# A change to a kernel

A Trainium2 kernel in Tile. Each change is traced through the code before it is run; then its result is given, and at the end why.

## The inputs

From the reference program:

~~~python
D_MODEL = 1024
BATCH = 1
SEQ = 2048
DEPTH = 1
ATTN_HEADS = 8
KV_HEADS = 2
Q_PER_KV = ATTN_HEADS // KV_HEADS
HEAD_DIM = 64
D_ATTN = ATTN_HEADS * HEAD_DIM
D_KV = KV_HEADS * HEAD_DIM
WINDOW = 128
BLOCK = 128
NUM_BUCKETS = 32
MAX_DISTANCE = 128
D_SSM = 512
SSM_GROUP = 16
N_SSM_GROUPS = D_SSM // SSM_GROUP
SSM_STATE = 64
N_DIRS = 2
N_BRANCHES = 2
EPS = 1e-6
NEG_INF = -1e30
D_IN = D_ATTN + 2 * D_KV + D_ATTN + 2 * D_SSM + N_BRANCHES * D_MODEL
SPLITS = (D_ATTN,
          D_ATTN + D_KV,
          D_ATTN + 2 * D_KV,
          2 * D_ATTN + 2 * D_KV,
          2 * D_ATTN + 2 * D_KV + D_SSM,
          2 * D_ATTN + 2 * D_KV + 2 * D_SSM)
kernel_name = "hybrid_gated_swa_s5_block"
_drawn_inputs = setup_inputs
def setup_inputs(seed: int = 0) -> dict:
    key = jax.random.key(seed)
    ks = jax.random.split(key, 24)
    nrm = lambda k, shape, scale: jax.random.normal(k, shape, jnp.float32) * scale
    L, G, P, C = DEPTH, N_SSM_GROUPS, SSM_STATE, SSM_GROUP
    a_im_init = math.pi * jnp.arange(P, dtype=jnp.float32)
    return {
        "x": nrm(ks[0], (BATCH, SEQ, D_MODEL), 1.0),
        "norm_gain": 1.0 + nrm(ks[1], (L, D_MODEL), 0.02),
        "w_in": nrm(ks[2], (L, D_MODEL, D_IN), D_MODEL ** -0.5),
        "b_gate": nrm(ks[3], (L, N_BRANCHES * D_MODEL), 0.02),
        "attn_sink": nrm(ks[4], (L, ATTN_HEADS), 0.5),
        "rel_bias_table": nrm(ks[5], (NUM_BUCKETS, ATTN_HEADS), 0.5),
        "ssm_a_re": -0.5 + nrm(ks[6], (L, N_DIRS, G, P), 0.01),
        "ssm_a_im": a_im_init + nrm(ks[7], (L, N_DIRS, G, P), 0.01),
        "ssm_log_dt": jax.random.uniform(ks[8], (L, N_DIRS, G), jnp.float32,
                                         math.log(1e-3), math.log(1e-1)),
        "ssm_b_re": nrm(ks[9], (L, N_DIRS, G, P, C), (2 * C) ** -0.5),
        "ssm_b_im": nrm(ks[10], (L, N_DIRS, G, P, C), (2 * C) ** -0.5),
        "ssm_c_re": nrm(ks[11], (L, N_DIRS, G, C, P), (2 * P) ** -0.5),
        "ssm_c_im": nrm(ks[12], (L, N_DIRS, G, C, P), (2 * P) ** -0.5),
        "ssm_d": nrm(ks[13], (L, D_SSM), 1.0),
        "w_glu": nrm(ks[14], (L, D_SSM, D_SSM), D_SSM ** -0.5),
        "b_glu": nrm(ks[15], (L, D_SSM), 0.02),
        "w_branch_attn": nrm(ks[16], (L, D_ATTN, D_MODEL), D_ATTN ** -0.5),
        "w_branch_ssm": nrm(ks[17], (L, D_SSM, D_MODEL), D_SSM ** -0.5),
        "w_out": nrm(ks[18], (L, D_MODEL, D_MODEL), D_MODEL ** -0.5),
        "final_norm_gain": 1.0 + nrm(ks[19], (D_MODEL,), 0.02),
    }
def setup_inputs(seed=0):
    import zlib
    import numpy as np
    out = dict(_drawn_inputs(seed))
    spreads = {}
    factors = {'norm_gain': 8.0,
     'b_gate': 21.74,
     'attn_sink': 8.0,
     'rel_bias_table': 3.25,
     'ssm_a_re': 64.0,
     'ssm_a_im': 46.2,
     'ssm_log_dt': 46.528,
     'ssm_b_re': 64.0,
     'ssm_b_im': 64.0,
     'ssm_c_re': 64.0,
     'ssm_c_im': 63.936,
     'b_glu': 40.097,
     'final_norm_gain': 8.044}
    for name, (base, spread) in spreads.items():
        noise = np.random.default_rng([zlib.crc32(name.encode()), seed]).standard_normal(out[name].shape)
        drawn = base * np.exp(spread * noise) if base else spread * noise
        out[name] = __import__('jax').numpy.asarray(drawn.astype(out[name].dtype))
    for name, factor in factors.items():
        out[name] = (out[name] * factor).astype(out[name].dtype)
    return out
~~~

## The kernel

This version passes the check below. Parts that the changes do not touch are left out, as marked.

~~~python
from contextlib import ExitStack
import concourse.bass as bass
import concourse.tile as tile
from concourse import mybir
from concourse._compat import with_exitstack
F32 = mybir.dt.float32
F32R = mybir.dt.float32r
I32 = mybir.dt.int32
BF16 = mybir.dt.bfloat16
AF = mybir.ActivationFunctionType
ALU = mybir.AluOpType
AX = mybir.AxisListType
PSUM = bass.MemoryType.PSUM
DRAM = bass.MemoryType.DRAM
S = 2048
D = 1024
KD = 8
BLK = 512
NBLK = 4
COL_Q, COL_K, COL_V, COL_ZA, COL_U, COL_ZS, COL_G = 0, 512, 640, 768, 1280, 1792, 2304
G, P, C, T = 32, 64, 16, 8
M = S // T
GB = 4
RATE1 = 1.336
RATEP = 2.2
RATE2 = 1.237
RATE3 = 1.499
WLAG = 2
WOP = 1
GELU_Q = 0.044715 ** 0.5
LAG = 3
# ... lines 32 to 41 left out
):
    nc = tc.nc
    V, A, Q, PE = nc.vector, nc.scalar, nc.gpsimd, nc.tensor
# ... lines 45 to 47 left out
    dram = ctx.enter_context(tc.tile_pool(name="dram", bufs=1, space=DRAM))
    def scratch(name, shape):
        if dbg and name in dbg:
            return dbg[name]
        return dram.tile(shape, F32, name=name)
# ... lines 53 to 62 left out
    bS = scratch("bS", [8, 512])
    zS = scratch("zS", [G // GB, 128, 15 * C])
    hS = scratch("hS", [2, 128, KD, BLK])
    const = ctx.enter_context(tc.tile_pool(name="const", bufs=1))
    wp = ctx.enter_context(tc.tile_pool(name="wp", bufs=1))
    h_pool = ctx.enter_context(ExitStack())
    stg = h_pool.enter_context(tc.tile_pool(name="stg", bufs=4))
    ps = ctx.enter_context(tc.tile_pool(name="ps", bufs=1, space=PSUM))
    PSB = {"pj": 3, "s1": 2, "s2": 2, "s3": 1}
    def bank(tag):
        return ps.tile([128, 512], F32, tag=tag, name=tag, bufs=PSB[tag])
    stores = []
    def store(dst, src):
        stores.append((1, dst, src))
    def flush(all_=False):
        keep = []
        for n, d, s in stores:
            if n <= 0 or all_:
                A.dma_start(out=d, in_=s)
            else:
                keep.append((n - 1, d, s))
        stores[:] = keep
    HALF = "half"
    sides = []
    laters = []
    def later(n, f):
        laters.append((n, f))
    def tick():
        flush()
        due = [f for n, f in laters if n <= 1]
        laters[:] = [(n - 1, f) for n, f in laters if n > 1]
        for f in due:
            f()
        turn()
    def turn():
        for sd in sides:
            if sd["done"]:
                continue
            sd["credit"] += 0.5 * sd["rate"]
            while sd["credit"] > 0.0:
                try:
                    sd["credit"] -= 0.5 if next(sd["gen"]) is HALF else 1.0
                except StopIteration:
                    sd["done"] = True
                    break
    def add_side(gen, rate=1.0):
        sd = {"gen": gen, "rate": rate, "credit": 0.0, "done": False}
        sides.append(sd)
        return sd
    def tick_side(sd):
        next(sd["gen"], None)
    def drain(sd):
        while not sd["done"]:
            tick()
    wraw = {}
    def load_w(key, src, kt, cols, tag="raw", bufs=2):
        r = wp.tile([128, KD, 128], F32, tag=tag, name="raw", bufs=bufs)
        v = r.rearrange("p k c -> p (k c)")[:, 0:kt * cols].rearrange("p (k c) -> p k c", k=kt)
        nc.sync.dma_start(out=v, in_=src.rearrange("(k p) c -> p k c", p=128))
        wraw[key] = v
    def low_part(eng, lo, r, hi):
        n = lo.shape[1]
        step = max(1, n // 4) if eng is Q else n
        for k in range(0, n, step):
            ks = slice(k, k + step)
            eng.tensor_tensor(lo[:, ks], r[:, ks], hi[:, ks].bitcast(F32), ALU.subtract)
    def split_w(key, kt, cols, tag="w", bufs=3, eng=Q):
        r = wraw.pop(key)
        res = []
        for nm in ("h", "l"):
            t = wp.tile([128, KD, 128], F32R, tag=tag + nm, name=tag + nm, bufs=bufs)
            res.append(t.rearrange("p k c -> p (k c)")[:, 0:kt * cols].rearrange("p (k c) -> p k c", k=kt))
        A.activation(res[0], r, AF.Copy)
        low_part(eng, res[1], r, res[0])
        return res
# ... lines 138 to 140 left out
    def wload_to(i):
        while wpos["load"] <= min(i, len(witems) - 1):
            r = wp.tile([128, KD, 128], F32, tag="raw", name="raw", bufs=2)
# ... lines 144 to 171 left out
    def wnext(ahead=1):
        wahead(1 + ahead)
        return wsplit.pop(0)
    def wahead(n):
        while len(wsplit) < n and wpos["split"] < len(witems):
            wsplit_next()
    def wpre():
        wload_to(1)
        wsplit_next()
    def mm3(pt, w, r, kt, start=True, stop=True):
        for k in range(kt):
            PE.matmul(pt, w[0][:, k], r[0][:, k], start=start and k == 0, stop=False)
            PE.matmul(pt, w[0][:, k], r[1][:, k], start=False, stop=False)
            PE.matmul(pt, w[1][:, k], r[0][:, k], start=False, stop=stop and k == kt - 1)
            if k == 3 and kt == KD:
                tick()
            elif k % 4 == 1:
                turn()
    ident = const.tile([128, 128], F32, name="ident")
    A.dma_start(out=ident, in_=c_ident)
    mhalf = const.tile([128, 4], F32, name="mhalf")
    V.memset(mhalf, -0.5)
    ngain = const.tile([128, KD], F32, name="ngain")
    A.dma_start(out=ngain, in_=norm_gain[0].rearrange("(k p) -> p k", p=128))
    hp = h_pool.enter_context(tc.tile_pool(name="hp", bufs=2))
    hblk = {}
    xt = {}
    def load_x(pool, b, tiles=range(4)):
        for i in tiles:
            t = pool.tile([128, D], F32, tag="x", name="x", bufs=8)
            nc.sync.dma_start(out=t, in_=x[b * BLK + i * 128:b * BLK + (i + 1) * 128, :])
            xt[b, i] = t
    def square(pool, b, i, ss):
        junk = pool.tile([128, D], BF16, tag="junk", name="junk", bufs=1)
        A.activation(junk, xt[b, i], AF.Square, accum_out=ss[:, i:i + 1])
    def stat(ss, rs, sl):
        V.tensor_scalar(rs[:, sl], ss[:, sl], 1.0 / D, 1e-6, ALU.mult, ALU.add)
        Q.tensor_tensor(rs[:, sl], rs[:, sl], mhalf[:, sl], ALU.pow)
    def make_h(pool, b):
        ss = pool.tile([128, 4], F32, tag="ss", name="ss", bufs=2)
        rs = pool.tile([128, 4], F32, tag="rs", name="rs", bufs=2)
# ... lines 213 to 219 left out
        for _ in range(3):
            yield
        hh = hp.tile([128, KD, BLK], F32R, tag="hh", name="hh")
        hl = hp.tile([128, KD, BLK], F32R, tag="hl", name="hl")
# ... lines 224 to 233 left out
    bg2 = const.tile([128, 16], F32, name="bg2")
    def load_bg2():
        A.dma_start(out=bg2, in_=b_gate[0].rearrange("(k p) -> p k", p=128))
        Q.tensor_scalar(bg2, bg2, 0.5, 1.0, ALU.mult, ALU.mult)
    def proj(kind, e, b, w):
        pt = bank("pj")
        mm3(pt, w, hblk[b], KD)
        evac(kind, e, b, pt)
    def start(pool, keys, wsplit, wt):
        ss = pool.tile([128, 4], F32, tag="ss", name="ss", bufs=2)
        rs = pool.tile([128, 4], F32, tag="rs", name="rs", bufs=2)
        def sq(i):
            square(pool, 0, i, ss)
            stat(ss, rs, slice(i, i + 1))
        def scale(i):
            V.tensor_scalar_mul(xt[0, i], xt[0, i], rs[:, i:i + 1])
# ... lines 250 to 254 left out
        hh = hp.tile([128, KD, BLK], F32R, tag="hh", name="hh")
        hl = hp.tile([128, KD, BLK], F32R, tag="hl", name="hl")
        hblk[0] = (hh, hl)
        pts = [bank("pj") for _ in keys]
        HB = BLK // 2
        def hk(k, c):
            pt = bank(("s1", "s2")[k % 2])[:, 0:HB]
            for i in range(2):
                PE.transpose(pt[:, i * 128:(i + 1) * 128], xt[0, c * 2 + i][:, k * 128:(k + 1) * 128], ident)
            cs = slice(c * HB, (c + 1) * HB)
            A.activation(hh[:, k, cs], pt, AF.Copy, scale=ngain[:, k:k + 1])
            V.scalar_tensor_tensor(hl[:, k, cs], pt, ngain[:, k:k + 1], hh[:, k, cs].bitcast(F32), ALU.mult, ALU.subtract)
        def mm(i, c, k, wi, hi):
            cs = slice(c * HB, (c + 1) * HB)
            PE.matmul(
                pts[i][:, cs], wt[keys[i]][wi][:, k], hblk[0][hi][:, k, cs], start=k == 0 and wi == 0 and hi == 0,
                stop=k == KD - 1 and wi == 1,
            )
# ... lines 273 to 311 left out
    def evac(kind, e, b, pt):
        tok = slice(b * BLK, (b + 1) * BLK)
        st = stg.tile([128, BLK], F32, tag="st", name="st")
# ... lines 315 to 322 left out
        elif kind == "v":
            A.activation(st, pt, AF.Copy)
            def flip():
                p2 = bank("s2")
                for i in range(4):
                    PE.transpose(p2[:, i * 128:(i + 1) * 128], st[:, i * 128:(i + 1) * 128], ident)
                s2 = stg.tile([128, BLK], F32, tag="st", name="st")
                A.activation(s2, p2, AF.Copy)
                store(vS[tok, :].rearrange("(a p) c -> p a c", p=128), s2.rearrange("p (a c) -> p a c", a=4))
# ... lines 332 to 335 left out
        elif kind in ("za", "zs"):
            th = stg.tile([128, BLK], F32, tag="th", name="th", bufs=2)
            A.activation(th, pt, AF.Tanh, scale=0.5)
            V.scalar_tensor_tensor(st, th, 1.0, pt, ALU.add, ALU.mult)
            store((zaS if kind == "za" else zsS)[row, tok], st)
        else:
            A.activation(st, pt, AF.Tanh, scale=0.5, bias=bg2[:, e:e + 1])
            store(gS[row, tok], st)
        tick()
    BASE = {"q": COL_Q, "k": COL_K, "v": COL_V, "za": COL_ZA, "u": COL_U, "zs": COL_ZS, "g": COL_G}
    def wcols(kind, e):
        c0 = BASE[kind] + e * 128
        return w_in[:, c0:c0 + 128]
    prm_pool = ctx.enter_context(ExitStack())
    prm = prm_pool.enter_context(tc.tile_pool(name="prm", bufs=1))
    wi_re = prm.tile([128, G, T], F32, name="wi_re")
    wi_im = prm.tile([128, G, T], F32, name="wi_im")
    wo_re = prm.tile([128, G, T], F32, name="wo_re")
    wo_im = prm.tile([128, G, T], F32, name="wo_im")
    rho = prm.tile([128, G], F32, name="rho")
    el_re = prm.tile([128, G, 16], F32, name="el_re")
    el_im = prm.tile([128, G, 16], F32, name="el_im")
    eh_re = prm.tile([128, G, 8], F32, name="eh_re")
    eh_im = prm.tile([128, G, 8], F32, name="eh_im")
    bx_re = prm.tile([128, G + 1, C], F32, name="bx_re")
    bx_im = prm.tile([128, G + 1, C], F32, name="bx_im")
    bb_re, bb_im = bx_re[:, 0:G], bx_im[:, 0:G]
    cc_re = prm.tile([128, G, C], F32, name="cc_re")
    cc_im = prm.tile([128, G, C], F32, name="cc_im")
    dd = prm.tile([128, G // GB], F32, name="dd")
    eye = prm.tile([128, C], F32, name="eye")
    class Later:
        def __init__(self):
            self.ops = []
        def __getattr__(self, name):
            return lambda *a, **k: self.ops.append(lambda: getattr(nc.vector, name)(*a, **k))
    def ssm_params(pool):
        n_ = [0]
        def sm(shape=(128, G), dt=F32):
            n_[0] += 1
            return pool.tile(list(shape), dt, name=f"sm{n_[0]}")
# ... lines 377 to 387 left out
        craw = {}
        for i, src in enumerate((ssm_c_re, ssm_c_im)):
            craw[i] = sm((128, 4, 128))
            for d in range(2):
# ... lines 392 to 397 left out
        for t in (bx_re, bx_im):
            Q.memset(t[:, G:], 0.0)
        for g in range(GB):
            nc.sync.dma_start(out=dd[g * 32:g * 32 + C], in_=ssm_d[0].rearrange("(i g c) -> g c i", g=GB, c=C)[g])
        yield 0.5
        pt = bank("s2")
# ... lines 404 to 408 left out
        nc.vector.tensor_copy(ld, pt[:, 64:96])
        for i, dst in enumerate((cc_re, cc_im)):
            pt = bank("s2")
            for a in range(4):
# ... lines 413 to 415 left out
        V = Later()
        def tt(o, a, b, op):
            V.tensor_tensor(o, a, b, op)
            return o
        def ts(o, a, s1, s2, o1, o2):
            if s2 is None:
                V.tensor_scalar(o, a, s1, None, o1)
            else:
                V.tensor_scalar(o, a, s1, s2, o1, o2)
            return o
        def stt(o, a, s, b, o1, o2):
            V.scalar_tensor_tensor(o, a, s, b, o1, o2)
            return o
        MAGIC = 12582912.0
        def rnd(a, mul):
            o = ts(sm(), a, mul, MAGIC, ALU.mult, ALU.add)
            return ts(o, o, MAGIC, None, ALU.subtract, None)
        def horner(z, cs):
            o = ts(sm(), z, cs[0], cs[1], ALU.mult, ALU.add)
            for c_ in cs[2:]:
                tt(o, o, z, ALU.mult)
                ts(o, o, c_, None, ALU.add, None)
            return o
# ... lines 439 to 501 left out
        def cmul(or_, oi_, a, b):
            tt(t1, a[0], b[0], ALU.mult)
            tt(t2, a[1], b[1], ALU.mult)
            t3 = n3
            t4 = n4
            tt(t3, a[0], b[1], ALU.mult)
            tt(t4, a[1], b[0], ALU.mult)
            tt(or_, t1, t2, ALU.subtract)
            tt(oi_, t3, t4, ALU.add)
# ... lines 511 to 520 left out
        tb = [pool.tile([128, G, C], F32, tag=f"tb{i}", name=f"tb{i}") for i in range(4)]
# ... lines 522 to 526 left out
        tt(tb[3], bb_im, crb, ALU.mult)
        tt(bb_re, tb[0], tb[1], ALU.subtract)
        tt(bb_im, tb[2], tb[3], ALU.add)
        e8 = ts(sm(), xr, 8.0, None, ALU.mult, None)
# ... lines 531 to 537 left out
        for _ in range(2):
            cmul(cs, sn, w, w)
        lo = lambda i: (el_re[:, :, i], el_im[:, :, i])
        hi = lambda i: (eh_re[:, :, i], eh_im[:, :, i])
        cmul(*lo(1), w, w)
        def powers(re, im, n):
            m = 2
            while m < n:
                a = (re[:, :, m // 2], im[:, :, m // 2])
                cmul(re[:, :, m], im[:, :, m], a, a)
                k = m - 1
                x_ = [t[:, :, 1:m] for t in (re, im)]
                y_ = [t[:, :, m:m + 1].to_broadcast([128, G, k]) for t in (re, im)]
                t_ = [t[:, :, 0:k] for t in tb]
                tt(t_[0], x_[0], y_[0], ALU.mult)
                tt(t_[1], x_[1], y_[1], ALU.mult)
                tt(t_[2], x_[0], y_[1], ALU.mult)
                tt(t_[3], x_[1], y_[0], ALU.mult)
                tt(re[:, :, m + 1:2 * m], t_[0], t_[1], ALU.subtract)
                tt(im[:, :, m + 1:2 * m], t_[2], t_[3], ALU.add)
                m *= 2
        def unit(re, im, n):
            a, b = tb[0][:, :, 0:n], tb[1][:, :, 0:n]
            tt(a, re, re, ALU.mult)
            tt(b, im, im, ALU.mult)
            tt(a, a, b, ALU.add)
            ts(a, a, -0.5, 1.5, ALU.mult, ALU.add)
            tt(re, re, a, ALU.mult)
            tt(im, im, a, ALU.mult)
# ... lines 567 to 571 left out
        unit(eh_re, eh_im, 8)
        for n, op in enumerate(V.ops):
            op()
            if n % 6 == 5:
                yield
    def ssm(pool):
        f, b_ = slice(0, 64), slice(64, 128)
        st = {}
        raw_u = {}
        NB = G // GB
        sh = [128, GB, T, C]
        def bc(t, i, wide):
            return t[:, i * GB:(i + 1) * GB].unsqueeze(3 if wide else 2).to_broadcast(sh)
        def product(o, p, q, eng):
            for n, (a, b, c, d, op) in enumerate(
                ((p[0], q[0], p[1], q[1], ALU.subtract), (p[0], q[1], p[1], q[0], ALU.add))
            ):
                for g in range(0, o[n].shape[1], 2 if eng is Q else GB):
                    if eng is Q:
                        gs = slice(g, g + 2)
                        tmp = [pool.tile([128, 2, T, C], F32, tag=f"t{m}", name=f"t{m}") for m in range(2)]
                    else:
                        gs = slice(0, GB)
                        r = rtile().rearrange("p g r m -> p g (r m)")
                        tmp = [r[:, m].rearrange("p (g j c) -> p g j c", g=GB, c=C) for m in range(2)]
                    eng.tensor_tensor(tmp[0], a[:, gs], b[:, gs], ALU.mult)
                    eng.tensor_tensor(tmp[1], c[:, gs], d[:, gs], ALU.mult)
                    eng.tensor_tensor(o[n][:, gs], tmp[0], tmp[1], op)
        def rtile():
            return pool.tile([128, 2, 2, M], F32, tag="rt", name="rt")
        def table(o, i, p_re, p_im, q_re, q_im, eng):
            pr, pi, qr, qi = bc(p_re, i, 1), bc(p_im, i, 1), bc(q_re, i, 0), bc(q_im, i, 0)
            product(o, (pr, pi), (qr, qi), eng)
        def prep_w(i, eng=Q):
            o = [pool.tile(sh, F32, tag=f"wt{n}", name=f"wt{n}") for n in range(2)]
            st[i] = {"wt": o}
            table(o, i, wi_re, wi_im, bb_re, bb_im, eng)
        def prep_o(i, eng=Q):
            raw_o[i] = [pool.tile(sh, F32, tag=f"wo{n}", name=f"wo{n}") for n in range(2)]
            table(raw_o[i], i, wo_re, wo_im, cc_re, cc_im, eng)
        def prep_e(i, half):
            e = [pool.tile([128, 2, M], F32, tag=t, name=t, bufs=2) for t in ("ec", "es")]
            g = slice(i * GB + half * 2, i * GB + half * 2 + 2)
            fs = [128, 2, 8, 16]
            p = [t[:, g].unsqueeze(3).to_broadcast(fs) for t in (eh_re, eh_im)]
            q = [t[:, g].unsqueeze(2).to_broadcast(fs) for t in (el_re, el_im)]
            product([t[:, :, 127:255].rearrange("p g (a b) -> p g a b", b=16) for t in e], p, q, Q)
            ph[i, half] = e
        def mirror_e(i, half):
            for n, t in enumerate(ph[i, half]):
                A.activation(t[:, :, 126::-1], t[:, :, 128:255], AF.Copy, scale=1.0 - 2.0 * n)
        def parts(hi, lo, raw):
            A.activation(hi, raw, AF.Copy)
            V.tensor_tensor(lo, raw, hi.bitcast(F32), ALU.subtract)
            return hi, lo
        def split_o(i):
            st[i]["ws"] = [
                parts(*(pool.tile(sh, F32R, tag=f"ws{n}{t}", name=f"ws{n}{t}") for t in "hl"), r)
                for n, r in enumerate(raw_o.pop(i))
            ]
        def sign_o(i):
            wo = raw_o[i]
            A.activation(wo[1], wo[1], AF.Copy, scale=-1.0)
            ncc = pool.tile([128, GB, C], F32, tag="ncc", name="ncc")
            A.activation(ncc, cc_im[:, i * GB:(i + 1) * GB], AF.Copy, scale=-1.0)
            st[i]["ncc"] = ncc
        def chan(t, g):
            return bass.AP(tensor=t.tensor, offset=t.offset + g * C * T * M, ap=[[M, T], [T * M, C], [1, M]])
        def load_u(i, half):
            lo = pool.tile([128, 2, M], F32R, tag=f"U{half}l", name=f"U{half}l", bufs=2)
            raw = lo.bitcast(F32)
            for j in range(2):
                A.dma_start(out=raw[:, j], in_=chan(uS, i * GB + half * 2 + j))
            raw_u[i, half] = lo, raw
        def split_u(i, half):
            hi = pool.tile([128, 2, M], F32R, tag=f"U{half}h", name=f"U{half}h", bufs=2)
            st[i].setdefault("U", []).append(parts(hi, *raw_u.pop((i, half))))
        def split_m(i):
            st[i]["M"] = parts(pool.tile([128, GB, 128], F32R, tag="Mh", name="Mh"), *st[i].pop("m"))
        def mats(i):
            s = st[i]
            wt = s["wt"]
            W = s["W"] = [pool.tile([128, 2, GB, 128], F32R, tag=t, name=t) for t in ("Wh", "Wl")]
            def low(n, pt):
                wh, wl = (t[:, n].rearrange("p g c -> p (g c)") for t in W)
                V.tensor_tensor(wl, pt, wh.bitcast(F32), ALU.subtract)
            last = None
            for n in range(2):
                pt = bank("s2")
                for g in range(GB):
                    PE.transpose(pt[:, g * 128:(g + 1) * 128], wt[n][:, g].rearrange("p j c -> p (j c)"), ident)
                if n == 1:
                    low(0, last)
                A.activation(W[0][:, n].rearrange("p g c -> p (g c)"), pt, AF.Copy)
                last = pt
                yield
            low(1, last)
        def zmat(i):
            g0 = i * GB
            s = st[i]
            sign_o(i)
            yield
            wo = raw_o[i]
            Z = pool.tile([128, 15 * C], F32, tag="Z", name="Z")
            pf, pb = bank("s2"), bank("s2")
            def two(t, g):
                return t[:, g0 + g:g0 + g + 2].rearrange("p g c -> p (g c)")
            for d, pt, o0, c0 in ((f, pf, 16, 0), (b_, pb, 0, 16)):
                for n, bt in enumerate((bx_re, bx_im)):
                    for g in range(GB):
                        PE.matmul(
                            pt[g * 32:(g + 1) * 32, o0:o0 + 112], two(bt, g)[d],
                            wo[n][:, g].rearrange("p j c -> p (j c)")[d, c0:c0 + 112], start=n == 0, stop=n == 1,
                        )
                yield
            for n, (bt, ct) in enumerate(((bx_re, cc_re[:, g0:g0 + GB]), (bx_im, s["ncc"]))):
                for g in range(GB):
                    PE.matmul(pf[g * 32:(g + 1) * 32, 0:16], two(bt, g), ct[:, g], start=n == 0, stop=n == 1)
            V.tensor_copy(Z[:, 0:112], pb[:, 0:112])
            V.tensor_copy(Z[:, 112:240], pf[:, 0:128])
            V.scalar_tensor_tensor(Z[:, 112:128], eye, dd[:, i:i + 1], Z[:, 112:128], ALU.mult, ALU.add)
            s["z"] = Z
        def load_m(i):
            lo = pool.tile([128, GB, 128], F32R, tag="Ml", name="Ml")
            raw = lo.bitcast(F32)
            for g in range(GB):
                A.dma_start(
                    out=raw[:, g],
                    in_=bass.AP(
                        tensor=zS.tensor, offset=zS.offset + (i * 128 + g * 32) * 15 * C,
                        ap=[[C, T], [15 * C, C], [1, 128]],
                    ),
                )
            st[i]["m"] = (lo, raw)
        def inject(i, g):
            s = st[i]
            if g % 2 == 0:
                X = pool.tile([128, 2, 2, M], F32, tag="X", name="X", bufs=3)
                s.setdefault("X", {})[g // 2] = X
                V.memset(X[:, :, :, 0:1], 0.0)
            X = s["X"][g // 2][:, g % 2]
            pt = bank("s1").rearrange("p (r m) -> p r m", r=2)
            for n in range(2):
                for m, (a, b) in enumerate(((0, 0), (0, 1), (1, 0))):
                    PE.matmul(pt[:, n], s["W"][a][:, n, g], s["U"][g // 2][b][:, g % 2], start=m == 0, stop=m == 2)
            A.activation(X[f, :, 1:M], pt[f, :, 0:M - 1], AF.Copy)
            A.activation(X[b_, :, 1:M], pt[b_, :, M - 1:0:-1], AF.Copy)
        def rotate(i, half, back):
            X = st[i]["X"][half][:, :, :, 1:M]
            c, s_ = (t[:, :, 0:M - 1].unsqueeze(2).to_broadcast([128, 2, 2, M - 1]) for t in ph[i, half])
            t = rtile()[:, :, :, 1:M]
            V.tensor_tensor(t, X[:, :, ::-1], s_, ALU.mult)
            V.tensor_tensor(X, X, c, ALU.mult)
            for r in range(2):
                V.tensor_tensor(X[:, :, r], X[:, :, r], t[:, :, r], ALU.add if r == back else ALU.subtract)
        def scan(i, half):
            X = st[i]["X"][half]
            for j in range(2):
                g = i * GB + half * 2 + j
                for r in range(2):
                    v = X[:, j, r, 1:M]
                    V.tensor_tensor_scan(v, rho[:, g:g + 1].to_broadcast([128, M - 1]), v, 0.0, ALU.mult, ALU.add)
        def high_h(i, half):
            X = st[i]["X"][half]
            H = [pool.tile([128, 2, 2, M], F32R, tag=t, name=t) for t in ("Hh", "Hl")]
            st[i]["H"] = H, ((f, X[f]), (b_, X[b_, :, :, ::-1]))
            for rows, xv in st[i]["H"][1]:
                A.activation(H[0][rows], xv, AF.Copy)
        def low_h(i):
            H, xs = st[i]["H"]
            for rows, xv in xs:
                V.tensor_tensor(H[1][rows], xv, H[0][rows].bitcast(F32), ALU.subtract)
        def emit(i, half):
            s = st[i]
            H = s["H"][0]
            pt = bank("s1")
            for j in range(2):
                g = half * 2 + j
                o = pt[:, j * M:(j + 1) * M]
                for m, (a, b) in enumerate(((0, 0), (0, 1), (1, 0))):
                    PE.matmul(o, s["M"][a][:, g], s["U"][half][b][:, j], start=m == 0, stop=False)
                for n in range(2):
                    for m, (a, b) in enumerate(((0, 0), (0, 1), (1, 0))):
                        w = s["ws"][n][a][:, g].rearrange("p j c -> p (j c)")
                        PE.matmul(o, w, H[b][:, j, n], start=False, stop=n == 1 and m == 2)
                if j == 0:
                    yield
            Y = stg.tile([128, BLK], F32, tag="st", name="Y")
            A.activation(Y, pt, AF.Copy)
            for j in range(2):
                store(chan(yS, i * GB + half * 2 + j), Y[:, j * M:(j + 1) * M])
        def frame(i, zs):
            nx = i + 1 if i + 1 < NB else None
            nn = i + 2 if i + 2 < NB else None
            ms = mats(nx) if nx else None
            inject(i, 0)
            next(zs)
            yield
            inject(i, 1)
            next(zs, None)
            yield
            rotate(i, 0, 0)
            A.dma_start(out=zS[i], in_=st[i].pop("z"))
            inject(i, 2)
            yield
            scan(i, 0)
            inject(i, 3)
            yield
            rotate(i, 0, 1)
            load_m(i)
            if nx:
                next(ms)
            yield
            if nx:
                prep_e(nx, 0)
                next(ms)
            yield
            if nx:
                next(ms, None)
            if nn:
                prep_w(nn)
            split_o(i)
            yield
            split_m(i)
            high_h(i, 0)
            yield
            low_h(i)
            rotate(i, 1, 0)
            yield
            scan(i, 1)
            yield
            rotate(i, 1, 1)
            if nx:
                prep_e(nx, 1)
            yield
            yield from emit(i, 0)
            yield
            high_h(i, 1)
            yield
            low_h(i)
            if nx:
                mirror_e(nx, 0)
            yield
            if nx:
                prep_o(nx, V)
                split_u(nx, 0)
            yield
            yield from emit(i, 1)
            if nx:
                split_u(nx, 1)
                mirror_e(nx, 1)
                if nn:
                    load_u(nn, 0)
                    load_u(nn, 1)
                zn = zmat(nx)
                next(zn)
                yield
                next(zn)
                nz.append(zn)
                yield
            st.pop(i)
        raw_o, ph, nz = {}, {}, []
        load_u(0, 0)
        load_u(0, 1)
        prep_w(0, V)
        prep_e(0, 0)
        prep_e(0, 1)
        yield
        prep_o(0, V)
        yield
        yield from mats(0)
        split_u(0, 0)
        split_u(0, 1)
        zn = zmat(0)
        next(zn)
        mirror_e(0, 0)
        mirror_e(0, 1)
        yield
        next(zn)
        nz.append(zn)
        load_u(1, 0)
        load_u(1, 1)
        prep_w(1)
        yield
        for i in range(NB):
            yield from frame(i, nz.pop())
    def bias_vectors(pool):
        bv = pool.tile([8, 512], F32, tag="tb0", name="bv")
        oh = pool.tile([32, 512], F32, tag="tb1", name="oh")
        tab = pool.tile([32, 8], F32, name="tab")
        mk = pool.tile([8, 512], F32, tag="tb2", name="mk")
        A.dma_start(out=oh, in_=c_bucket)
        A.dma_start(out=mk, in_=c_mask)
        A.dma_start(out=tab, in_=rel_bias_table)
        def mm():
            pt = bank("s2")
            PE.matmul(pt[0:8], tab, oh, start=True, stop=True)
            V.tensor_tensor(bv, pt[0:8], mk, ALU.add)
        later(8, mm)
        later(10, lambda: A.dma_start(out=bS, in_=bv))
    def attention(pool, order):
        bias = pool.tile([128, 8, 384], F32, name="bias", tag="bias", bufs=1)
        nsk = pool.tile([128, 8], F32, tag="nsk", name="nsk", bufs=1)
        sk = pool.tile([128, 8], F32, tag="sk", name="sk", bufs=1)
        A.dma_start(out=sk, in_=attn_sink.partition_broadcast(128))
        V.tensor_scalar(nsk, sk, -1.0, None, ALU.mult)
        A.dma_start(out=bias, in_=bass.AP(tensor=bS.tensor, offset=bS.offset, ap=[[1, 128], [512, 8], [1, 384]]))
        kst = pool.tile([128, 2, 2, S], F32R, tag="kst", name="kst", bufs=1)
        vst = pool.tile([128, S // 128, 2, 128], F32R, tag="vst", name="vst", bufs=1)
        kv = {}
        def kv_load(n):
            tok = slice(n * 512, (n + 1) * 512)
            r = pool.tile([128, 4, 384], F32, tag="p", name="kvr", bufs=2).rearrange("p h c -> p (h c)")
            kr = r[:, 0:1024].rearrange("p (h t) -> p h t", h=2)
            vr = r[:, 1024:1536].rearrange("p (a h c) -> p a h c", a=4, h=2)
            A.dma_start(out=kr[0:64], in_=kS[:, tok].rearrange("(h p) t -> p h t", p=64))
            A.dma_start(out=vr, in_=vS[tok].rearrange("(a p) (h c) -> p a h c", p=128, h=2))
            kv[n] = (kr, vr)
        kv_load(3)
        kv_load(2)
        for _ in range(4):
            yield
        for n in range(3, -1, -1):
            tok = slice(n * 512, (n + 1) * 512)
            kr, vr = kv.pop(n)
            ka, kb = kst[:, 0, :, tok], kst[:, 1, :, tok]
            vh = vst[:, n * 4:(n + 1) * 4, :, 0:64]
# ... lines 899 to 901 left out
            A.activation(vh, vr, AF.Copy)
            V.tensor_tensor(ka[64:128], kr[0:64], ka[0:64].bitcast(F32), ALU.subtract)
            V.tensor_tensor(kb[0:64], kr[0:64], ka[0:64].bitcast(F32), ALU.subtract)
            V.tensor_tensor(vst[:, n * 4:(n + 1) * 4, :, 64:128], vr, vh.bitcast(F32), ALU.subtract)
            yield
            yield
# ... lines 908 to 911 left out
        def load(u):
            n, kv = u
            qr = pool.tile([64, 4, 128], F32, tag="qr", name="qr", bufs=2)
            A.dma_start(
                out=qr, in_=qS[kv * 256:(kv + 1) * 256, n * 128:(n + 1) * 128].rearrange("(h p) t -> p h t", p=64)
            )
            st[u] = dict(qr=qr)
        def loadz(u):
            n, kv = u
            za = pool.tile([128, 2, 128], F32, tag="za", name="za", bufs=2)
            A.dma_start(
                out=za, in_=zaS[kv * 256:(kv + 1) * 256, n * 128:(n + 1) * 128].rearrange("(h p) t -> p h t", p=128)
            )
            st[u]["za"] = za
        def qsplit(u):
            s = st[u]
            qs = pool.tile([128, 4, 128], F32R, tag="qs", name="qs", bufs=2)
            A.activation(qs[0:64], s["qr"], AF.Copy)
            V.tensor_tensor(qs[64:128], s["qr"], qs[0:64].bitcast(F32), ALU.subtract)
            s["qs"] = qs
            n, kv = u
            k0, k1 = max(n - 1, 0), min(n + 2, S // 128)
            s["k"] = (k0, k1)
            s["w"] = (k1 - k0) * 128
            s["p"] = pool.tile([128, 4, 384], F32, tag="p", name="p", bufs=2)
            s["sml"] = pool.tile([128, 8, 4], F32, tag="sml", name="sml", bufs=3)
# ... lines 938 to 965 left out
        def norm(u, half):
            s = st[u]
            w, p = s["w"], s["p"]
            hs = slice(half * 2, half * 2 + 2)
            mx, nm, es, den, rec = (s["sml"][:, i, hs] for i in range(5))
            V.tensor_tensor(den, den, es, ALU.add)
            V.reciprocal(rec, den)
            for j in range(2):
                h = half * 2 + j
                V.tensor_scalar_mul(p[:, h, 0:w], p[:, h, 0:w], rec[:, j:j + 1])
        def trans(u, i):
            s = st[u]
            if i >= s["k"][1] - s["k"][0]:
                return
            pt = bank("s2")
            for h in range(4):
                PE.transpose(pt[:, h * 128:(h + 1) * 128], s["p"][:, h, i * 128:(i + 1) * 128], ident)
            ph = pool.tile([128, 512], F32R, tag="ph", name="ph", bufs=3)
            pl = pool.tile([128, 512], F32R, tag="pl", name="pl", bufs=3)
            A.activation(ph, pt, AF.Copy)
            s[i] = (ph, pl)
            return lambda: V.tensor_tensor(pl, pt, ph.bitcast(F32), ALU.subtract)
        def values(u, i):
            n, kv = u
            s = st[u]
            nk = s["k"][1] - s["k"][0]
            if i >= nk:
                return
            if i == 0:
                s["po"] = bank("s3")
            for r, t in enumerate(s[i]):
                PE.matmul(
                    s["po"], vst[:, s["k"][0] + i, kv], t, start=i == 0 and r == 0, stop=i == nk - 1 and r == 1
                )
        def gather(u):
            po = st[u]["po"]
            st[u]["up"] = up = pool.tile([64, 4, 128], F32, tag="up", name="up", bufs=1)
            A.activation(up, po[64:128].rearrange("p (h t) -> p h t", h=4), AF.Copy)
        def result(u):
            n, kv = u
            s = st.pop(u)
            po, up = s["po"], s["up"]
            ob = pool.tile([128, 2, 128], F32, tag="ob", name="ob", bufs=2)
            pv = po[0:64].rearrange("p (h t) -> p h t", h=4)
            for par in range(2):
                V.tensor_tensor(ob[par * 64:(par + 1) * 64], pv[:, par::2], up[:, par::2], ALU.add)
            V.scalar_tensor_tensor(ob, ob, 0.5, s["za"], ALU.mult, ALU.mult)
            late.append((aS[kv * 256:(kv + 1) * 256, n * 128:(n + 1) * 128].rearrange("(h p) t -> p h t", p=128), ob))
        def put():
            if late:
                d_, o_ = late.pop()
                A.dma_start(out=d_, in_=o_)
        while "q1" not in ready:
            yield
        NU = len(order)
# ... lines 1021 to 1026 left out
        def unit(i):
            return order[i] if 0 <= i < NU else None
# ... lines 1029 to 1071 left out
    with tc.manual_schedule():
# ... lines 1073 to 1075 left out
        BO = (2, 3, 1, 0)
        wo = {}
        def wo_load(n, k, r):
            nc.sync.dma_start(
                out=r, in_=w_out[0, k * 128:(k + 2) * 128, n * BLK:(n + 1) * BLK].rearrange("(k p) c -> p k c", p=128)
            )
        def h_split(b, k, r):
            if k == 0:
                hblk[b] = [hp.tile([128, KD, BLK], F32R, tag=t, name=t) for t in ("hh", "hl")]
            hh, hl = hblk[b]
            ks = slice(k, k + 2)
            A.activation(hh[:, ks], r, AF.Copy)
            for j in range(2):
                for c in range(2):
                    cs = slice(c * 256, (c + 1) * 256)
                    Q.tensor_tensor(hl[:, k + j, cs], r[:, j, cs], hh[:, k + j, cs].bitcast(F32), ALU.subtract)
        def wo_split(n, k, r, eng):
            if (0, n) not in wo:
                wo[0, n] = hp.tile([128, KD, BLK], F32R, tag="hh", name="woh")
                wo[1, n] = hp.tile([128, KD, BLK], F32R, tag="hl", name="wol")
# ... lines 1096 to 1121 left out
        xp = s1.enter_context(tc.tile_pool(name="xp", bufs=1))
        wI = s1.enter_context(tc.tile_pool(name="wI", bufs=1))
        s2 = ExitStack()
        hx = s2.enter_context(tc.tile_pool(name="hx", bufs=1))
        wlist = [("u", 0), ("u", 1), ("u", 2), ("u", 3), ("k", 0), ("v", 0)]
        wt = {}
        def wsplit1(key):
            if len(wt) < 3:
                wt[key] = split_w(key, KD, 128)
                return
            r = wraw.pop(key)
            th = wI.tile([128, KD, 128], F32R, name=f"wh{key[0]}{key[1]}")
            tl = wI.tile([128, KD, 128], F32R, name=f"wl{key[0]}{key[1]}")
            A.activation(th, r, AF.Copy)
            low_part(Q, tl, r, th)
            wt[key] = (th, tl)
        def spill(b, k):
            ks = slice(k, k + 2)
            t = hx.tile([128, 2, BLK], F32, tag="hx", name="hx", bufs=2)
            for j in range(2):
                for c in range(2):
                    cs = slice(c * 256, (c + 1) * 256)
                    hi, lo = (hblk[b][n][:, k + j, cs].bitcast(F32) for n in range(2))
                    Q.tensor_tensor(t[:, j, cs], hi, lo, ALU.add)
            store(hS[b, :, ks], t)
# ... lines 1147 to 1150 left out
        for b in range(NBLK):
            gen = None
            for i, key in enumerate(wlist):
# ... lines 1154 to 1161 left out
                if b == 2 and i == 1:
                    s2.close()
                    spool = s1.enter_context(tc.tile_pool(name="spool", bufs=1))
# ... lines 1165 to 1194 left out
        def chain():
            with tc.tile_pool(name="sp", bufs=1) as sp:
                yield from ssm(sp)
            prm_pool.close()
            with tc.tile_pool(name="ap", bufs=1) as ap:
                yield from attention(ap, order)
            open_final()
            yield from gelu_prep(BO[0], 0)
            yield from attn_prep(BO[0], 0)
            load_zs(BO[0], 0)
            load_zs(BO[0], 1)
        GC = 0.7978845608028654
        fin = {}
        def open_final():
            fp = fin["fp"] = ctx.enter_context(tc.tile_pool(name="fp", bufs=1))
            bgl = fin["bgl"] = fp.tile([128, 4], F32, name="bgl")
            A.dma_start(out=bgl, in_=b_glu[0].rearrange("(k p) -> p k", p=128))
            V.tensor_scalar(bgl, bgl, 0.5, None, ALU.mult)
            fg = fin["fg"] = fp.tile([128, D], F32, name="fg")
            A.dma_start(out=fg, in_=final_norm_gain.partition_broadcast(128))
        def ftile(shape, dt, tag, name, bufs=1):
            return fin["fp"].tile(shape, dt, tag=tag, name=name, bufs=bufs)
        def gtile(name):
            return stg.tile([128, BLK], F32, tag="st", name=name)
        def ttile(name):
            return stg.tile([128, BLK], F32, tag="th", name=name, bufs=2)
# ... lines 1221 to 1225 left out
            def ld(e):
                t = ftile([128, D], F32, "xr", "yt", 3)
                y = t[:, 0:BLK].rearrange("p (j m) -> p j m", j=T)
                A.dma_start(out=y, in_=yS[e * 128:(e + 1) * 128, :, b * 64:(b + 1) * 64])
                ta = t[:, BLK:D]
                tl[e] = (y.rearrange("p j m -> p m j"), ta, ta.rearrange("p (m j) -> p m j", j=T))
            def g0(e):
                yv, ta, tav = tl[e]
                A.activation(tav, yv, AF.Square, scale=GELU_Q)
            def g1(e):
                yv, ta, tav = tl[e]
                V.scalar_tensor_tensor(tav, tav, 1.0, yv, ALU.add, ALU.mult)
            def g2(e):
                yv, ta, tav = tl[e]
                A.activation(ta, ta, AF.Tanh, scale=GC)
            def g3(e):
                yv, ta, tav = tl[e]
                V.scalar_tensor_tensor(tav, tav, 1.0, yv, ALU.add, ALU.mult)
                A.activation(gh[:, e], ta, AF.Copy)
            def g4(e):
                yv, ta, tav = tl.pop(e)
                V.tensor_tensor(gl[:, e], ta, gh[:, e].bitcast(F32), ALU.subtract)
            def g12(e):
                g1(e)
                g2(e)
# ... lines 1251 to 1268 left out
            def ld(e):
                ar[e] = gtile("ar")
                A.dma_start(out=ar[e], in_=aS[e * 128:(e + 1) * 128, tok])
# ... lines 1272 to 1285 left out
        def load_zs(b, e):
            zst[b, e] = gtile("zs")
            A.dma_start(out=zst[b, e], in_=zsS[e * 128:(e + 1) * 128, b * BLK:(b + 1) * BLK])
        def load_gt(b, e):
            gts[b, e] = []
            for n in range(2):
                gt = gtile("gt")
                A.dma_start(out=gt, in_=gS[n * D + e * 128:n * D + (e + 1) * 128, b * BLK:(b + 1) * BLK])
                gts[b, e].append(gt)
# ... lines 1295 to 1344 left out
                    def low(e=e, r=m):
                        V.scalar_tensor_tensor(ml[e], r, 0.5, mh[e].bitcast(F32), ALU.mult, ALU.subtract)
# ... lines 1347 to 1361 left out
        def load_xr(b, t, q=None):
            r0 = b * BLK + t * 128
            xrs[b, t] = ftile([128, D], F32, "xr", "xr", 3)
            (q or nc.sync).dma_start(out=xrs[b, t], in_=x[r0:r0 + 128, :])
# ... lines 1366 to 1410 left out
            def f1():
                jk = ttile("jk").bitcast(BF16)
                A.activation(jk, xr, AF.Square, accum_out=sm[:, 0:1])
            def f2():
                V.tensor_scalar(sm[:, 1:2], sm[:, 0:1], 1.0 / D, 1e-6, ALU.mult, ALU.add)
                Q.tensor_tensor(sm[:, 1:2], sm[:, 1:2], mhalf[:, 0:1], ALU.pow)
            def f3():
                V.scalar_tensor_tensor(xr, xr, sm[:, 1:2], fin["fg"], ALU.mult, ALU.mult)
            def f4():
                A.dma_start(out=out[r0:r0 + 128, :], in_=xr)
# ... lines 1421 to 1474 left out
_INS = ['x', 'norm_gain', 'w_in', 'b_gate', 'attn_sink', 'rel_bias_table', 'ssm_a_re', 'ssm_a_im',
        'ssm_log_dt', 'ssm_b_re', 'ssm_b_im', 'ssm_c_re', 'ssm_c_im', 'ssm_d', 'w_glu', 'b_glu',
        'w_branch_attn', 'w_branch_ssm', 'w_out', 'final_norm_gain']
_OUTS = [((1, 2048, 1024), 'float32')]
def _consts():
# ... lines 1480 to 1491 left out
    return [("c_ident", ident), ("c_bucket", bucket), ("c_mask", mask), ("c_eye", _np.tile(ident[:16, :16], (8, 1)))]
def kernel(**inputs):
# ... lines 1494 to 1500 left out
    for name, a in [(n, _np.ascontiguousarray(inputs[n])) for n in _INS] + _consts():
        arrays[f"in_{name}_dram"] = a
        args.append(nc.dram_tensor(f"in_{name}_dram", a.shape, _mybir.dt.from_np(a.dtype), kind="ExternalInput").ap())
    for i, (shape, dtype) in enumerate(_OUTS):
        dt = _mybir.dt.from_np(_np.dtype(dtype))
        args.append(nc.dram_tensor(f"out_{i}_dram", shape, dt, kind="ExternalOutput").ap())
# ... lines 1507 to 1512 left out
~~~

## The check

Each version is built for the chip and then run in the instruction-level simulator with its race detector on. The run must end, and the outputs must be finite and agree with the reference within bounds. A version can fail by a data race, a semaphore race, a deadlock, NaN or inf, wrong values, a read of memory that it has not written, or a refusal by the build. The simulator fills memory that was never written with NaN and refuses most reads of bytes that still belong to an earlier tile. Tile gives a tile its slot at its first write; tiles of one tag take their slots in the order in which the code first writes them, while other ready work may be reordered; a deadlock over slots is found when the kernel is built.

## Change 1, to the kernel above

~~~diff
--- before.py
+++ after.py
@@ -22,7 +22,7 @@
 M = S // T
 GB = 4
 RATE1 = 1.336
-RATEP = 2.2
+RATEP = 2.6
 RATE2 = 1.237
 RATE3 = 1.499
 WLAG = 2
@@ -399,7 +399,8 @@
             Q.memset(t[:, G:], 0.0)
         for g in range(GB):
             nc.sync.dma_start(out=dd[g * 32:g * 32 + C], in_=ssm_d[0].rearrange("(i g c) -> g c i", g=GB, c=C)[g])
-        yield 0.5
+        for _ in range(9):
+            yield
         pt = bank("s2")
         for i in range(3):
             PE.transpose(pt[:, i * 32:(i + 1) * 32], raw[:, i], ident[0:32, 0:32])
@@ -582,21 +583,33 @@
         sh = [128, GB, T, C]
         def bc(t, i, wide):
             return t[:, i * GB:(i + 1) * GB].unsqueeze(3 if wide else 2).to_broadcast(sh)
+        work = []
         def product(o, p, q, eng):
-            for n, (a, b, c, d, op) in enumerate(
-                ((p[0], q[0], p[1], q[1], ALU.subtract), (p[0], q[1], p[1], q[0], ALU.add))
-            ):
-                for g in range(0, o[n].shape[1], 2 if eng is Q else GB):
+            def part(n, a, b, c, d, op, gs):
+                if eng is Q:
+                    tmp = [pool.tile([128, 2, T, C], F32, tag=f"t{m}", name=f"t{m}") for m in range(2)]
+                else:
+                    r = rtile().rearrange("p g r m -> p g (r m)")
+                    tmp = [r[:, m].rearrange("p (g j c) -> p g j c", g=GB, c=C) for m in range(2)]
+                eng.tensor_tensor(tmp[0], a[:, gs], b[:, gs], ALU.mult)
+                eng.tensor_tensor(tmp[1], c[:, gs], d[:, gs], ALU.mult)
+                eng.tensor_tensor(o[n][:, gs], tmp[0], tmp[1], op)
+            for n, x_ in enumerate(((p[0], q[0], p[1], q[1], ALU.subtract), (p[0], q[1], p[1], q[0], ALU.add))):
+                w = 2 if eng is Q else GB
+                for g in range(0, o[n].shape[1], w):
                     if eng is Q:
-                        gs = slice(g, g + 2)
-                        tmp = [pool.tile([128, 2, T, C], F32, tag=f"t{m}", name=f"t{m}") for m in range(2)]
+                        work.append(lambda n=n, x_=x_, g=g: part(n, *x_, slice(g, g + w)))
                     else:
-                        gs = slice(0, GB)
-                        r = rtile().rearrange("p g r m -> p g (r m)")
-                        tmp = [r[:, m].rearrange("p (g j c) -> p g j c", g=GB, c=C) for m in range(2)]
-                    eng.tensor_tensor(tmp[0], a[:, gs], b[:, gs], ALU.mult)
-                    eng.tensor_tensor(tmp[1], c[:, gs], d[:, gs], ALU.mult)
-                    eng.tensor_tensor(o[n][:, gs], tmp[0], tmp[1], op)
+                        part(n, *x_, slice(g, g + w))
+        def drain_work():
+            while work:
+                work.pop(0)()
+        count = [0]
+        def slot():
+            count[0] += 1
+            if work and (count[0] % 2 == 0 or len(work) > 3):
+                work.pop(0)()
+            yield
         def rtile():
             return pool.tile([128, 2, 2, M], F32, tag="rt", name="rt")
         def table(o, i, p_re, p_im, q_re, q_im, eng):
@@ -687,8 +700,8 @@
             for n, (bt, ct) in enumerate(((bx_re, cc_re[:, g0:g0 + GB]), (bx_im, s["ncc"]))):
                 for g in range(GB):
                     PE.matmul(pf[g * 32:(g + 1) * 32, 0:16], two(bt, g), ct[:, g], start=n == 0, stop=n == 1)
-            V.tensor_copy(Z[:, 0:112], pb[:, 0:112])
-            V.tensor_copy(Z[:, 112:240], pf[:, 0:128])
+            A.activation(Z[:, 0:112], pb[:, 0:112], AF.Copy)
+            A.activation(Z[:, 112:240], pf[:, 0:128], AF.Copy)
             V.scalar_tensor_tensor(Z[:, 112:128], eye, dd[:, i:i + 1], Z[:, 112:128], ALU.mult, ALU.add)
             s["z"] = Z
         def load_m(i):
@@ -760,101 +773,98 @@
             A.activation(Y, pt, AF.Copy)
             for j in range(2):
                 store(chan(yS, i * GB + half * 2 + j), Y[:, j * M:(j + 1) * M])
-        def frame(i, zs):
+        def frame(i):
             nx = i + 1 if i + 1 < NB else None
             nn = i + 2 if i + 2 < NB else None
             ms = mats(nx) if nx else None
+            zs = zmat(i)
             inject(i, 0)
+            yield from slot()
             next(zs)
-            yield
             inject(i, 1)
+            yield from slot()
+            rotate(i, 0, 0)
+            next(zs)
+            inject(i, 2)
+            yield from slot()
+            scan(i, 0)
+            next(zs)
+            inject(i, 3)
+            if i > 0:
+                mirror_e(i, 1)
+            yield from slot()
             next(zs, None)
-            yield
-            rotate(i, 0, 0)
+            rotate(i, 0, 1)
+            if nx:
+                prep_e(nx, 0)
+            yield from slot()
             A.dma_start(out=zS[i], in_=st[i].pop("z"))
-            inject(i, 2)
-            yield
-            scan(i, 0)
-            inject(i, 3)
-            yield
-            rotate(i, 0, 1)
-            load_m(i)
             if nx:
                 next(ms)
-            yield
+            yield from slot()
             if nx:
-                prep_e(nx, 0)
                 next(ms)
-            yield
+            split_o(i)
+            yield from slot()
+            load_m(i)
+            high_h(i, 0)
             if nx:
                 next(ms, None)
             if nn:
                 prep_w(nn)
-            split_o(i)
-            yield
-            split_m(i)
-            high_h(i, 0)
-            yield
+            yield from slot()
             low_h(i)
             rotate(i, 1, 0)
-            yield
+            yield from slot()
+            split_m(i)
             scan(i, 1)
-            yield
+            yield from slot()
             rotate(i, 1, 1)
             if nx:
                 prep_e(nx, 1)
-            yield
+            yield from slot()
+            yield from slot()
             yield from emit(i, 0)
-            yield
+            yield from slot()
             high_h(i, 1)
-            yield
+            yield from slot()
             low_h(i)
             if nx:
                 mirror_e(nx, 0)
-            yield
+            yield from slot()
             if nx:
                 prep_o(nx, V)
                 split_u(nx, 0)
-            yield
+            yield from slot()
             yield from emit(i, 1)
             if nx:
                 split_u(nx, 1)
-                mirror_e(nx, 1)
-                if nn:
-                    load_u(nn, 0)
-                    load_u(nn, 1)
-                zn = zmat(nx)
-                next(zn)
-                yield
-                next(zn)
-                nz.append(zn)
-                yield
+            if nn:
+                load_u(nn, 0)
+                load_u(nn, 1)
             st.pop(i)
-        raw_o, ph, nz = {}, {}, []
+            yield from slot()
+        raw_o, ph = {}, {}
         load_u(0, 0)
         load_u(0, 1)
         prep_w(0, V)
         prep_e(0, 0)
         prep_e(0, 1)
+        drain_work()
         yield
         prep_o(0, V)
         yield
         yield from mats(0)
         split_u(0, 0)
         split_u(0, 1)
-        zn = zmat(0)
-        next(zn)
         mirror_e(0, 0)
         mirror_e(0, 1)
-        yield
-        next(zn)
-        nz.append(zn)
         load_u(1, 0)
         load_u(1, 1)
         prep_w(1)
         yield
         for i in range(NB):
-            yield from frame(i, nz.pop())
+            yield from frame(i)
     def bias_vectors(pool):
         bv = pool.tile([8, 512], F32, tag="tb0", name="bv")
         oh = pool.tile([32, 512], F32, tag="tb1", name="oh")
~~~

### Trace

1. Hunks in diff order.
- `RATEP` goes from 2.2 to 2.6, presumably the pace of the `ssm_params` side.
- `ssm_params`: one `yield 0.5` becomes nine plain yields before `pt = bank("s2")`.
- `product`: Pool (`Q`) parts become lambdas in `work`; `V` parts still run at once. `drain_work` and `slot` are new. Tags `t0`, `t1`, `rt`, `ec`, `es`, `wt0`, `wt1` are touched.
- `zmat`: two PSUM to `Z` copies move from `V` to `A`.
- `frame`: `zmat(i)` now starts inside frame i; `mirror_e(i, 1)`, `prep_e(nx, 0)`, the zS write, `load_m`, `split_o`, `split_m` move; yields become `slot()`.
- Prologue: `drain_work()` is added, the `zmat(0)` steps and one yield removed.

2. `ssm_params`. `turn` subtracts 0.5 only for `HALF`, so it would charge `yield 0.5` 1, like a plain yield, and the replacement costs 8 more. With N yields in the operation loop, the side took (N+1)/2.2 units of pace and now takes (N+9)/2.6, equal at N = 43. The true N and the launch and closing lines (1165 to 1194) are left out. No buffer is held across the nine yields except the raw loads, whose readers come later either way. The `s2` bank is allocated after them.

3. The lambdas. `lambda n=n, x_=x_, g=g: part(n, *x_, slice(g, g + w))` binds the loop variables. `w` is free, but it is 2 for every Q call and each `product` call has its own frame. For `prep_w`, `shape[1]` is 4: four parts, in order (n0,g0), (n0,g2), (n1,g0), (n1,g2). For `prep_e` it is 2: two parts, n0 and n1. Temporaries are [128,2,8,16], which matches [128,2,8,16] in `prep_e` and the two-group slices in `prep_w`. Operands are SBUF only, so Pool may take them.

4. Prologue. `prep_w(0, V)` writes at once. `prep_e(0, 0)` and `prep_e(0, 1)` queue four parts and `drain_work()` runs them before `mirror_e(0, ...)`. `mats(0)` finishes reading `wt` before `prep_w(1)` queues four. The loop starts with `work` = 4, count = 0.

5. Question: does `mats(1)` read `wt` before Pool wrote it? Frame 0: slot 1 (count 1, length 4 > 3) pops n0g0, leaving 3. Slot 2 pops n0g2, leaving 2. Slot 3 pops nothing. Slot 4 pops n1g0, leaving 1. `prep_e(1, 0)` makes 3; slot 5 is odd and 3 is not > 3, so no pop. The first `next(ms)` transposes only `wt[0]`, whose two parts are written. Slot 6 pops n1g2. The second `next(ms)` transposes `wt[1]`, now complete. The margin is one slot, but every byte is written.

6. Rest of frame 0. Two e(1,0) parts remain; `prep_w(2)` makes 6. Slots 8 and 9 pop both e(1,0) parts, slots 10, 11, 12 pop three w(2) parts (`prep_e(1, 1)` having added 2 before slot 11), slot 14 the fourth, slot 16 e(1,1) n0. Slots 13, 15, 17 pop nothing. `mirror_e(1, 0)` stands before slot 15, after both its parts. One part, e(1,1) n1, survives the frame.

7. A frame has 17 slots, so parity flips. Frame 1: slot 1 is count 18 and pops the leftover, before `mirror_e(i, 1)`, which stands just before slot 4. `prep_e(2, 0)` is popped at slots 5 and 7. w(3) goes at 8, 9, 11, 13; e(2,1) at 15 and 17. `mirror_e(2, 0)` is safe and the queue is empty. `mats(2)` reads w(2), complete since frame 0.

8. Frame 2 (counts 35 to 51): e(3,0) goes at slots 6 and 8, w(4) at 9, 10, 11, 12, e(3,1) at 14 and 16. Queue empty. Frames 3 and 5 repeat frame 1's pattern, frame 4 repeats frame 2's. Frame 6 has no `nn`: e(7,0) at 6 and 8, e(7,1) at 12 and 14. Frame 7 queues nothing, so nothing runs after the pool closes.

9. Slots of the deferred tiles. `ec`/`es` have two buffers. `prep_e(nx, 0)` follows `rotate(i, 0, 1)`, the last reader of ph[i,0]; `prep_e(nx, 1)` follows `rotate(i, 1, 1)`. Deferral only makes the first writes later, and FIFO popping keeps tag order. `wt` has one buffer: `prep_w(nn)` follows all transposes of `mats(nx)`; its last `next` reads only PSUM and `Wh`. No circular wait.

10. `zmat(i)` has three yields. Frame i steps it after slots 1, 2, 3, 4, the last with a default, so no StopIteration escapes. `z` is set on the fourth step and popped for the zS DMA after slot 5. `sign_o(i)` precedes both the matmuls and `split_o(i)`, which pops `raw_o[i]` after the second `next(ms)`. `prep_o(nx, V)` comes later, so `wo0`/`wo1` are free.

11. Question: can `pf` and `pb` fill both `s2` banks while someone else needs one? They live from step 2 to step 4 of `zmat`. In between only `inject` (`s1`), `rotate`, `scan` and `mirror_e` run on this side; `mats(nx)` asks for `s2` after slot 5. Elsewhere, printed `s2` users are `flip` for kind "v" and `bias_vectors`; the earlier form also held both banks over two yields. The lines that time the sides are left out, and no printed line puts an `s2` request inside the hold.

12. The copies on `A`. ScalarE may read PSUM and write fp32 SBUF. Columns 0:112 of `pb` and 0:128 of `pf` have been written in all four 32-row groups. A later `start` clears has_written bits, not data, as the Trainium skill's PSUM page states, so columns 16:128 survive the matmuls on 0:16. V's `scalar_tensor_tensor` on Z[:, 112:128] now depends across engines on A's write; the same tile is named, so the tracked dependence supplies the wait.

13. Remaining moves. `Wh`/`Wl` are rewritten from `next(ms)` after all four injects. `load_m(i)` follows the zS write through the same DRAM tile; `split_m(i)` before `scan(i, 1)` precedes `emit(i, 0)`. `mirror_e(i, 1)` precedes `rotate(i, 1, 0)`. `load_u(nn)` follows `emit(i, 1)`, so the two-deep U slot is released. `st[nx]` is set when `prep_w` is called, not when its parts run, so `split_u(nx, 0)` finds it.

14. Pace. An old frame with a successor had 19 yields; the new one has 17 slots plus two in `emit`, also 19. The last frame gains two and the prologue loses one. Attention and final loads shift by a single step, later, so their DRAM sources are stored no later relative to them.

15. Weighing. No fault was found. The riskiest access is frame 0's transpose of `wt[1]`, closed by the slot 6 pop (`count[0] % 2 == 0`) immediately before it. The residual doubt is the unseen timing around `ssm_params` and its neighbours. The forecast is a pass.

Verdict before the run: it passes the check (chance of passing: 87 in 100).

### Result

The version passed the check. It also gave the right result on a Trainium2 chip.

## Why change 1 passed

A near version read memory that it had not written, or went out of bounds:

~~~text
RuntimeError: Attempt to read data for sbuf tensor ec_2206 (id: 267) accessed memory that's potentially conflicting with
  - ec_1777 (line 626, id: 198)
~~~

From that version to this one:

~~~diff
--- before.py
+++ after.py
@@ -608,5 +608,5 @@
         def slot():
             count[0] += 1
-            if count[0] % 2 == 0 and work:
+            if work and (count[0] % 2 == 0 or len(work) > 3):
                 work.pop(0)()
             yield
~~~

The queued Pool products must run before their readers, and the only thing that orders them is when the code pops them. In `slot`, `if work and (count[0] % 2 == 0 or len(work) > 3):` decides this. Recounted for frame 0: the queue starts at 4, the first slot pops on the length test, and the sixth slot pops the last part of `wt[1]` just before the second `next(ms)` transposes it. One part of e(1,1) is left; count 18 pops it before `mirror_e(i, 1)` in frame 1.

The near version pops only on even counts. Frame 0 then makes 8 pops for 12 queued parts and leaves two of w(2) and both of e(1,1). Counts 18 and 20 take the w(2) parts, so `mirror_e(i, 1)` reads an `ec` that no product has written. That is likely the message's ec_2206, in the slot of ec_1777 (with `bufs=2`, likely that of half 1 of frame 0). By the same count, `wt[1]` would be transposed in frame 0 with one part missing; the message does not name that. The rule comes from the code and the message: a deferred write must be issued before its reader.

The trace in hindsight. The forecast was right. Steps 5 to 8 decided it; their pop counts recount correctly, and the length test supplies the first early pop.

Step 11 is false twice. "Elsewhere, printed `s2` users are `flip` for kind "v" and `bias_vectors`": `ssm_params`, `hk` and `trans` also take `s2`. "only `inject` (`s1`), `rotate`, `scan` and `mirror_e`": `rotate(i, 0, 0)` comes before `zmat`'s second step, and frame 0's fourth slot pops a Pool product inside the hold.

Steps 2, 11 and 14 rested partly on left-out scheduling lines. The result settles their doubts about side timing and bank holds for this version.

To carry over. When writes are moved into a queue drained by a paced popper, count queue length and pops, across frames and both parities, up to each reader, the mirror and the transpose included.
